# A change to a kernel

A Trainium2 kernel in raw Bass. Each change is traced through the code before it is run; then its result is given, and at the end why.

## The inputs

From the reference program:

~~~python
D_MODEL = 1024
BATCH = 1
SEQ = 512
DEPTH = 1
DEC_BATCH = 8
DEC_SEQ = 1
PAST_LEN = 4096
PAGE_SIZE = 128
D_A = D_MODEL
D_B = D_MODEL
D_C = D_MODEL
K_A = 3
K_B = 31
CHUNK = 128
C_GROUPS = 8
C_HEAD = D_C // C_GROUPS
N_BRANCH = 3
SPLIT_WIDTHS = (D_A, D_A, D_A, D_B, D_B, D_C, D_C, N_BRANCH * D_MODEL)
D_IN_TOTAL = 3 * D_A + 2 * D_B + 2 * D_C + N_BRANCH * D_MODEL
N_EXPERTS = 16
N_EXPERT_GROUPS = 4
EXPERTS_PER_GROUP = N_EXPERTS // N_EXPERT_GROUPS
TOP_K = 2
D_EXPERT = D_MODEL // 2
ALPHA = (2 * DEPTH) ** 0.25
BETA = (8 * DEPTH) ** -0.25
LN_EPS = 1e-5
kernel_name = 'parallel_conv_chunkmlp_moe_decode_step'
_drawn_inputs = setup_inputs
def setup_inputs(seed: int = 0) -> dict:
    key = jax.random.key(seed)
    ks = iter(jax.random.split(key, 40))
    f32 = jnp.float32
    def nrm(shape, scale):
        return jax.random.normal(next(ks), shape, f32) * scale
    return {
        'x_prompt': nrm((BATCH, SEQ, D_MODEL), 1.0),
        'x_sample': nrm((DEC_BATCH, DEC_SEQ, D_MODEL), 1.0),
        'state_conv_a': nrm((DEPTH, DEC_BATCH, K_A - 1, D_A), 1.0),
        'state_conv_b': nrm((DEPTH, DEC_BATCH, K_B - 1, D_B), 1.0),
        'w_in': nrm((DEPTH, D_MODEL, D_IN_TOTAL), D_MODEL ** -0.5),
        'conv_a_w': nrm((DEPTH, K_A, D_A), K_A ** -0.5),
        'w_a_out': nrm((DEPTH, D_A, D_MODEL), BETA * D_A ** -0.5),
        'conv_b_w': nrm((DEPTH, K_B, D_B), K_B ** -0.5),
        'conv_b_bias': nrm((DEPTH, D_B), 0.02),
        'norm_b_g': 1.0 + nrm((DEPTH, D_B), 0.1),
        'norm_b_b': nrm((DEPTH, D_B), 0.02),
        'w_b_out': nrm((DEPTH, D_B, D_MODEL), BETA * D_B ** -0.5),
        'v_norm_g': 1.0 + nrm((DEPTH, D_C), 0.1),
        'v_norm_b': nrm((DEPTH, D_C), 0.02),
        'w_spatial': nrm((DEPTH, C_GROUPS, CHUNK, CHUNK), CHUNK ** -0.5),
        'b_spatial': 1.0 + nrm((DEPTH, C_GROUPS, CHUNK), 0.1),
        'w_c_out': nrm((DEPTH, D_C, D_MODEL), BETA * D_C ** -0.5),
        'w_o': nrm((DEPTH, D_MODEL, D_MODEL), BETA * D_MODEL ** -0.5),
        'ln1_g': 1.0 + nrm((DEPTH, D_MODEL), 0.1),
        'ln1_b': nrm((DEPTH, D_MODEL), 0.02),
        'router_w': nrm((D_MODEL, N_EXPERTS), D_MODEL ** -0.5),
        'router_b': nrm((N_EXPERTS,), 0.01),
        'expert_w_gate': nrm((DEPTH, N_EXPERTS, D_MODEL, D_EXPERT), D_MODEL ** -0.5),
        'expert_w_up': nrm((DEPTH, N_EXPERTS, D_MODEL, D_EXPERT), D_MODEL ** -0.5),
        'expert_w_down': nrm((DEPTH, N_EXPERTS, D_EXPERT, D_MODEL), BETA * D_EXPERT ** -0.5),
        'ln2_g': 1.0 + nrm((DEPTH, D_MODEL), 0.1),
        'ln2_b': nrm((DEPTH, D_MODEL), 0.02),
    }
def setup_inputs(seed=0):
    import zlib
    import numpy as np
    out = dict(_drawn_inputs(seed))
    spreads = {}
    factors = {'norm_b_b': 8.0, 'v_norm_b': 2.778, 'ln2_b': 2.816, 'conv_b_bias': 3.829}
    for name, (base, spread) in spreads.items():
        noise = np.random.default_rng([zlib.crc32(name.encode()), seed]).standard_normal(out[name].shape)
        drawn = base * np.exp(spread * noise) if base else spread * noise
        out[name] = __import__('jax').numpy.asarray(drawn.astype(out[name].dtype))
    for name, factor in factors.items():
        out[name] = (out[name] * factor).astype(out[name].dtype)
    return out
~~~

## The kernel

This version passes the check below. Parts that the changes do not touch are left out, as marked.

~~~python
from contextlib import ExitStack, nullcontext
import concourse.bass as bass
from concourse import mybir
F32 = mybir.dt.float32
F32R = mybir.dt.float32r
BF16 = mybir.dt.bfloat16
I32 = mybir.dt.int32
ALU = mybir.AluOpType
ACT = mybir.ActivationFunctionType
AX = mybir.AxisListType
P = 128
D = 1024
KB = D // P
TP, TS = 512, 8
T = TP + TS
HALF = T // 2
NTB = 5
KA, KC = 3, 31
E, EF = 16, 512
# ... lines 20 to 25 left out
C = 96
PASSES = -(-T // C)
TURN = [PER_GROUP * (t % GROUPS) + t // GROUPS for t in range(E)]
EARLY = E - GROUPS
ALPHA = 2.0 ** 0.25
EPS = 1e-5
# ... lines 32 to 37 stand in the diff
N_GC = N_U + KB
N_GB = N_GC + 2 * KB
# ... lines 40 to 47 stand in the diff
DONE = {name: i + 1 for i, (name, _) in enumerate(ROUNDS)}
TILE = dict(ROUNDS)
BEFORE = {name: next((n for n, t in reversed(ROUNDS[:i]) if t == tile), None) for i, (name, tile) in enumerate(ROUNDS)}
class Tally:
    def __init__(self, eng, sem, start=0):
        self.eng, self.sem, self.base, self.n, self.var = eng, sem, start, 0, None
    def inc(self, ins):
        ins.then_inc(self.sem, 1)
        self.n += 1
    def value(self, lag=0):
        now = self.base + self.n - lag
        return now if self.var is None else self.var + now
    def wait(self, lag=0):
        self.eng.wait_ge(self.sem, self.value(lag))
    def enter(self, i, per):
        self.outer, self.per, self.var, self.n0 = self.n, per, i * per, self.n
    def leave(self, count):
        assert self.n - self.n0 == self.per, (self.n - self.n0, self.per)
        self.var, self.n = None, self.n0 + self.per * count
def rep(ap, axis, n):
    v = ap.unsqueeze(axis)
    shape = list(v.shape)
    shape[axis] = n
    return v.to_broadcast(shape)
def build(nc, x_prompt, x_sample, state_conv_a, state_conv_b, w_in, conv_a_w, w_a_out, conv_b_w, conv_b_bias,
# ... lines 73 to 85 left out
    with ExitStack() as ctx:
# ... lines 87 to 96 left out
        def place(name, where, shape, dt=F32, plus=0):
            return nc.alloc_sbuf_tensor_at(name, shape, dt, offset=at[where] + plus)
        def sb(name, shape, dt=F32):
            size = 1
            for n in shape[1:]:
                size *= n
            region(name, size * (2 if dt == BF16 else 4))
            return place(name, name, shape, dt)
        def sem(name):
            return ctx.enter_context(nc.semaphore(name))
        p_hi, p_lo = place("p_hi", "P_HI", [P, KB, T], F32R), place("p_lo", "P_LO", [P, KB, T], F32R)
        q_hi, q_lo = place("q_hi", "Q_HI", [P, KB, T], F32R), place("q_lo", "Q_LO", [P, KB, T], F32R)
        x_hi, x_lo = place("x_hi", "X_HI", [P, KB, T], F32R), place("x_lo", "X_LO", [P, KB, T], F32R)
        cb = place("cb", "CB", [P, KB, T])
        v = place("v", "V", [P, KB, T])
        m = place("m", "M", [P, KB, T])
        sig_b = place("sig_b", "V", [P, KB, T])
        vt = place("vt", "Q_HI", [P, 4, D])
# ... lines 115 to 121 stand in the diff
        x_tok = place("x_tok", "V", [P, 4, D])
        rows = place("rows", "M", [NROWS, D])
        xs_tok = place("xs_tok", "M", [TS, D], plus=D * 4)
        sb_tok = place("sb_tok", "M", [120, 2, D], plus=2 * D * 4)
# ... lines 126 to 143 left out
        b_pad = sb("b_pad", [P, KC - 1 + T])
        a_pad = sb("a_pad", [P, KA - 1 + T])
        acc_b = sb("acc_b", [P, T])
        acc_a = sb("acc_a", [P, T])
        par = sb("par", [P, KB * NROWS])
        bs = sb("bs", [P, KB, P])
        w00 = sb("w00", [P, KB])
# ... lines 151 to 158 stand in the diff
        std = sb("std", [P, T])
        sums_b = acc_b
        sums = acc_a
        eps_t = sb("eps_t", [P, 2])
        rw = sb("rw", [P, KB, E])
# ... lines 164 to 175 left out
        s_agg = sb("s_agg", [P, 4])
        s_max, s_sum, s_w1, s_w2, s_ps, s_t = (sb(f"s{i}", [P, NTB]) for i in range(6))
# ... lines 178 to 191 stand in the diff
        share_hi = place("share_hi", "Q_HI", [C, 4 * P], F32R, plus=NTB * D * 4 + 4 * C * 4)
        share_lo = place("share_lo", "Q_HI", [C, 4 * P], F32R, plus=NTB * D * 4 + 4 * C * 4 + 4 * P * 4)
        block_mean = place("block_mean", "acc_a", [P, P], plus=960)
        spread = place("spread", "acc_a", [TS, P], plus=960 + P * 4)
        y_out = place("y_out", "b_pad", [C, D], plus=6 * NTB * E * 4)
        u = place("u", "ws_t", [C, EF], plus=2016)
        u_hi = place("u_hi", "ev4", [P, FB, C], F32R, plus=C * 4)
        u_hi_last = place("u_hi_last", "ev0", [P, FB, C], F32R)
        u_lo_last = place("u_lo_last", "bs", [P, FB, C], F32R)
        u_lo = place("u_lo", "par", [P, FB, C], F32R)
        onehot = place("onehot", "acc_a", [P, NTB, C], BF16)
# ... lines 203 to 211 stand in the diff
        assert cursor[0] <= nc.sbuf_usable_end - 64, (cursor[0], nc.sbuf_usable_end)
        pr = [ctx.enter_context(nc.psum_tensor(f"pr{i}", [P, 2, 512], F32)) for i in range(2)]
        work = [ctx.enter_context(nc.psum_tensor(f"work{i}", [P, 2, 512], F32)) for i in range(2)]
        xs_in, rows_in, states_in, spatial_in, late_in = (sem(n) for n in ("xs_in", "rows_in", "states_in", "spatial_in", "late_in"))
        x_in = [sem(f"x_in{b}") for b in range(4)]
        const_ready, pool_chain = sem("const_ready"), sem("pool_chain")
        x_turned, x_rounded, x_split = sem("x_turned"), sem("x_rounded"), sem("x_split")
# ... lines 219 to 224 left out
        round_done = sem("round_done")
        dve_chain = sem("dve_chain")
        setup_done = sem("setup_done")
        summed = sem("summed")
        x_mean_ready, z_ready, sq_ready, zg_ready = (sem(n) for n in ("x_mean_ready", "z_ready", "sq_ready", "zg_ready"))
        wo_in = [sem(f"wo_in{j}") for j in range(4)]
        wo_centred, bias_ready, b_row_in = sem("wo_centred"), sem("bias_ready"), sem("b_row_in")
        tok_std = sem("tok_std")
        var_logits_mm = sem("var_logits_mm")
        centred = sem("centred")
        std_ready = sem("std_ready")
        std_used = sem("std_used")
        v_ready = sem("v_ready")
        tails_ready = sem("tails_ready")
        tails_out = sem("tails_out")
        vt_ready = sem("vt_ready")
        a_split, b_split, c_split, merged_split = sem("a_split"), sem("b_split"), sem("c_split"), sem("merged_split")
        conv_done = sem("conv_done")
# ... lines 243 to 264 left out
        class Pass:
            def __init__(self, tag):
# ... lines 267 to 270 left out
                self.hi = {k: sem(tag + f"{k}_hi") for k in MATRICES}
# ... lines 272 to 275 left out
                self.stored, self.half_stored, self.half_ready = sem(tag + "stored"), sem(tag + "half_stored"), sem(tag + "half_ready")
        first, further = Pass("first_"), Pass("more_")
# ... lines 278 to 285 stand in the diff
        def work_wait(eng, name):
            if BEFORE[name]:
                eng.wait_ge(*READ[BEFORE[name]])
# ... lines 289 to 308 left out
        def rounded(kind, i, last=False, opening=False, slots=None):
            return ring[:, RING_AT[slots or ("last" if last else kind + "0" if opening else kind)][i]]
        def before_chunk(ps, kind, i, t, last=False, second=False):
# ... lines 312 to 323 left out
        def _(sp):
            sp.dma_start(xs_tok[:], x_sample[:, 0, :]).then_inc(xs_in, 16)
            def load_x(b):
                sp.dma_start(x_tok[:, b, :], x_prompt[0, b * P:(b + 1) * P, :]).then_inc(x_in[b], 16)
# ... lines 328 to 349 left out
            def pairs(n0, gate, out_v):
                with sp.Fori(0, KB) as o:
                    load(0, o * 2 + n0, in_v, o * P + gate)
                    load(1, o * 2 + (n0 + 1), out_v, o * P)
            def singles(n0, view, col0):
                with sp.Fori(0, KB // 2) as i:
                    for s in range(2):
                        load(s, i * 2 + (n0 + s), view, i * 2 * P + (col0 + s * P))
            pairs(N_GA, G_A, a_out_v)
            singles(N_U, in_v, C_U)
            sp.dma_start(new_a_sample[0, :, 0:KA - 2, :], state_conv_a[0, :, 1:KA - 1, :]).then_inc(states_out, 16)
            sp.dma_start(new_b_sample[0, :, 0:KC - 2, :], state_conv_b[0, :, 1:KC - 1, :]).then_inc(states_out, 16)
# ... lines 362 to 380 left out
            def load_back():
                sp.dma_start(h_back[:, 0:4, :], h_rows[0:TP, :].rearrange("(b p) n -> p b n", p=P)).then_inc(back_in, 16)
                for i in range(2):
                    sp.dma_start(sh_back[:, i * (CS // 2):(i + 1) * (CS // 2)],
                                 h_rows[TP:T, :].rearrange("s (i c x) -> i s c x", i=2, x=CS // 2)[i]).then_inc(back_in, 16)
# ... lines 386 to 463 left out
        def _(pool):
            chain = Tally(pool, pool_chain)
# ... lines 466 to 492 left out
            pool.iota(c4[:].rearrange("p b (g i) -> p (b g) i", i=PER_GROUP), pattern=[[0, NTB * GROUPS], [-1, PER_GROUP]],
                      base=PER_GROUP, channel_multiplier=0, allow_small_or_imprecise_dtypes=True).then_inc(const_ready, 1)
# ... lines 495 to 504 left out
            pool.iota(iota, pattern=[[1, C]], base=1, channel_multiplier=0,
                      allow_small_or_imprecise_dtypes=True).then_inc(const_ready, 1)
# ... lines 507 to 531 left out
            chain.wait()
            chain.inc(pool.affine_select(out=spread[:], in_=spread[:], compare_op=ALU.is_ge, fill=0.0, base=0,
                                         pattern=[[1, P]], channel_multiplier=-rows_of))
            chain.wait()
# ... lines 536 to 538 left out
            chain.wait()
            chain.inc(pool.affine_select(out=block_mean[:].rearrange("p (s c) -> p s c", c=rows_of), in_=block_mean[:].rearrange("p (s c) -> p s c", c=rows_of),
                                         compare_op=ALU.is_ge, fill=0.0, base=0, pattern=[[-rows_of, TS], [0, rows_of]], channel_multiplier=1))
            chain.wait()
            pool.affine_select(out=block_mean[:].rearrange("p (s c) -> p s c", c=rows_of), in_=block_mean[:].rearrange("p (s c) -> p s c", c=rows_of),
                               compare_op=ALU.is_ge, fill=0.0, base=rows_of - 1, pattern=[[rows_of, TS], [0, rows_of]],
                               channel_multiplier=-1).then_inc(const_ready, 1)
# ... lines 546 to 581 left out
        def _(act):
            act.sem_inc(evacuated, 2)
            def round_w(slot, use, n):
                act.wait_ge(raw_in[slot], use * 16 + 16)
                act.wait_ge(proj_done, n + 1)
                for h in range(2):
                    k = slice(h * KB // 2, (h + 1) * KB // 2)
                    act.activation(w_hi[:, slot, k], raw[:, slot, k], ACT.Copy).then_inc(w_rounded, 1)
            def evacuate(n, src, out, func=ACT.Copy):
                act.wait_ge(proj_done, n + 3)
                act.activation(out, src[:, :, 0:HALF], func).then_inc(evacuated, 1)
            def halves(ap):
                return ap.rearrange("p (h t) -> p h t", h=2)
            act.wait_ge(x_turned, 1)
            act.activation(x_hi[:, :, TP:T], pr[1][:, 0, 0:KB * TS].rearrange("p (k s) -> p k s", s=TS), ACT.Copy).then_inc(x_rounded, 1)
            for b in range(4):
                if b == 3:
# ... lines 599 to 606 stand in the diff
                if r == 1:
                    act.dma_start(ws_nat[:], w_spatial[0].rearrange("g t s -> t g s")).then_inc(spatial_in, 16)
                if r == 2:
# ... lines 610 to 613 left out
                if r == 4:
                    act.dma_start(rw[:], router_w.rearrange("(k p) e -> p k e", p=P)).then_inc(late_in, 16)
                if r == 5:
                    act.dma_start(rb[:], router_b.partition_broadcast(P)).then_inc(late_in, 16)
            def column_block(j, with_loads=False):
                for r, (out, func, g) in enumerate(((halves(ev[0][:]), ACT.Sigmoid, 1), (halves(ev[1][:]), ACT.Copy, 1),
                                                    (None, ACT.Copy, 0), (halves(ev[2][:]), ACT.Copy, 2),
                                                    (halves(ev[3][:]), ACT.Copy, 2), (halves(ev[4][:]), ACT.Copy, 3))):
                    n = j * 6 + r
                    next_w(r % 2, j * 3 + r // 2, n)
# ... lines 624 to 629 stand in the diff
                    evacuate(n, pr[r % 2], out, func)
            column_block(0, with_loads=True)
            with act.Fori(1, KB) as j:
                column_block(j)
            def round_wo(i):
                act.wait_ge(proj_done, N_WO + i + 1)
                for h in range(2):
# ... lines 637 to 647 stand in the diff
                            n = i * 4 + (n0 + 2 * b + s)
                            if last and b and s:
                                round_wo(0)
                            else:
                                next_w(s, i * 2 + (n0 // 2 + b), n)
                            if s == 0:
                                act.wait_ge(gated, mm + 26)
                            evacuate(n, pr[s], halves(ev[2 * b + s][:]), ACT.Copy if s else ACT.Sigmoid)
# ... lines 656 to 661 stand in the diff
                        n = i * 2 + (n0 + s)
                        next_w(s, i + n0 // 2, n)
                        act.wait_ge(gated, i * 2 + (m0 + s + 26))
                        evacuate(n, pr[s], halves(ev[2 * s][:]))
            def root(name, k):
                act.wait_ge(round_done, DONE[name])
# ... lines 668 to 692 stand in the diff
            act.activation(agg[0:1, 0, 0:1], eps_t[0:1, 0:1], ACT.Sqrt)
            for i in range(KB):
# ... lines 695 to 699 left out
                act.activation(m[:, i, :], m[:, i, :], ACT.Copy, scale=par[:, i * NROWS + R_L1G:i * NROWS + R_L1G + 1]).then_inc(zg_ready, 1)
            def rounded_parts(ps, kind, s, use, t, free=(), last=False, chunks=range(CH), opening=False, second=False, slots=None):
                act.wait_ge(ps.landed[kind][s], use * 16 + 16)
                for i in chunks:
                    if i not in free:
                        act.wait_ge(*before_chunk(ps, "up" if slots == "up" else kind, i, t + (1 if slots == "up" else 0), last or slots == "down", second))
                    act.activation(rounded(kind, i, last, opening, slots), chunk(kind, s, i), ACT.Copy).then_inc(ps.hi[kind], 1)
# ... lines 707 to 715 left out
            act.activation(lg[0:E, :].rearrange("p (h t) -> p h t", h=2), pr[0][0:E, :, 0:HALF], ACT.Copy).then_inc(lg_ready, 1)
            act.wait_ge(logits_ready, 1)
            act.activation(probs[:], probs[:], ACT.Exp).then_inc(exp_ready, 1)
            def u_in_last(ps, t, part):
                act.wait_ge(ps.u_turned, t * 2 + 1 + part)
                act.activation(u_hi_last[:, part * FB // 2:(part + 1) * FB // 2].rearrange("p f t -> p (f t)"),
                               pr[1][:, 0, part * FB // 2 * C:(part + 1) * FB // 2 * C], ACT.Copy).then_inc(ps.u_hi_ready, 1)
            def tokens_in(ps, m, t):
                act.wait_ge(ps.turned, t + 2)
                act.activation(hs_hi[:, m % 2].rearrange("p (h k) t -> p h (k t)", h=2), work[0][:, :, 0:KB // 2 * C], ACT.Copy).then_inc(ps.hs_hi_ready, 1)
            def u_in(ps, t):
                act.wait_ge(ps.u_turned, t * 2 + 2)
                act.activation(u_hi[:].rearrange("p f t -> p (f t)"), pr[1][:, 0, 0:FB * C], ACT.Copy).then_inc(ps.u_hi_ready, 2)
            def rows_out(ps, t):
                act.wait_ge(ps.done["down"], t * CH + 2 * CH)
                act.wait_ge(ps.stored, t * 16 + 16)
                act.activation(y_out[:].rearrange("p (h n) -> p h n", h=2), work[1][0:C], ACT.Copy).then_inc(ps.y_ready, 1)
            def last_rows_out(ps, t, q, row0):
                x = E - 1
                for h in range(2):
                    cols = slice(h * D // 2, (h + 1) * D // 2)
                    act.wait_ge(ps.done["down"], t * CH + CH + 2 * (h + 1))
                    act.activation(y_last[:, cols], work[0][0:C, h, :], ACT.Copy).then_inc(ps.half_ready, 1)
                    if ps is first:
                        if h == 0:
                            act.wait_ge(end_mm, 2)
                            act.activation(share_hi[:], pr[1][0:C, 1, :], ACT.Copy).then_inc(end_act, 1)
                        act.activation(y_last_hi[:, cols], work[0][0:C, h, :], ACT.Copy).then_inc(end_act, 1)
                    act.wait_ge(ps.half_ready, q * 2 + (h + 1))
                    act.dma_start(y_rows[bass.ds(x * C + row0, C), cols], y_last[:, cols]).then_inc(ps.half_stored, 16)
# ... lines 746 to 809 left out
            def scaled(b):
                act.wait_ge(var_ready, (3, 5, 6)[b])
                act.activation(y_a[:, b, :], y_a[:, b, :], ACT.Copy, scale=agg[:, b % 2, 3:4]).then_inc(std2_ready, 1)
            def normalised():
# ... lines 814 to 816 left out
                act.activation(sz_in, sy_a, ACT.Copy).then_inc(end_act, 1)
# ... lines 818 to 820 left out
                act.activation(s_agg[:, 1:2], pr[0][:, 0, 2 * CS:2 * CS + 1], ACT.Copy, scale=-1.0).then_inc(end_act, 1)
# ... lines 822 to 844 left out
        def _(pe):
            pe.sem_inc(proj_done, 2)
            pe.wait_ge(const_ready, 1)
# ... lines 848 to 851 left out
            for b in range(4):
                pe.wait_ge(x_in[b], 16)
                if b == 1:
                    pe.wait_ge(x_split, 1)
# ... lines 856 to 858 left out
                if b == 3:
                    pe.wait_ge(x_split, 2)
                    for _ in range(10):
                        pe.transpose(pr[0][:, 0, 0:P], ident[:], ident[:])
            def setup_rows():
# ... lines 864 to 866 left out
                mm.then_inc(round_done, 1)
                pe.wait_ge(states_in, 16)
                for i in range(2):
                    work_wait(pe, f"sb{i}")
# ... lines 871 to 875 left out
                    mm.then_inc(round_done, 1)
            def setup_spatial():
                pe.wait_ge(const_ready, 3)
                pe.wait_ge(conv_done, KB)
                work_wait(pe, "ws0")
                for g in range(KB):
                    mm = pe.transpose(work[TILE["ws0"]][:, g // 4, g % 4 * P:(g % 4 + 1) * P], ws_nat[:, g, :], ident[:])
                mm.then_inc(round_done, 1)
            def project(slot, n, hi, lo, wait_free=True, ready=None):
                if wait_free:
                    pe.wait_ge(evacuated, n + 1)
                for k in range(KB):
                    if k % (KB // 2) == 0:
                        pe.wait_ge(w_split, n * 2 + (5 + k // (KB // 2)))
                    if ready is not None:
                        pe.wait_ge(ready, k + 1)
                    for w, x in ((w_hi, hi), (w_hi, lo), (w_lo, hi)):
                        for h in range(2):
                            mm = pe.matmul(pr[slot][:, h, 0:HALF], w[:, slot, k, :], x[:, k, h * HALF:(h + 1) * HALF],
                                           start=(k == 0 and w is w_hi and x is hi), stop=(k == KB - 1 and w is w_lo))
                mm.then_inc(proj_done, 1)
            def mean(name, z):
                work_wait(pe, name)
                for h in range(2):
                    mm = pe.matmul(work[TILE[name]][:, h, 0:HALF], mean_w[:], z[:, h * HALF:(h + 1) * HALF], start=True, stop=True)
                mm.then_inc(round_done, 1)
            def project_first():
                for h in range(2):
                    pe.wait_ge(x_split, 4 + h)
# ... lines 905 to 916 left out
            with pe.Fori(1, KB) as j:
                for r in range(6):
                    project(r % 2, j * 6 + r, x_hi, x_lo)
            def pairs(n0, count, hi, lo, ready):
                with pe.Fori(0, count) as o:
# ... lines 922 to 929 stand in the diff
            pe.wait_ge(const_ready, 2)
            pe.wait_ge(summed, 1)
            mean("meanV", sums)
            setup_spatial()
# ... lines 934 to 964 stand in the diff
                for i in range(2):
                    g = 2 * q + i
                    for c in range(4):
# ... lines 968 to 981 stand in the diff
                project(i % 2, N_WO + i, q_hi, q_lo, wait_free=i < 2, ready=None if i else merged_split)
            def logits(blocks):
                for k in blocks:
                    for h in range(2):
                        mm = pe.matmul(pr[0][0:E, h, 0:HALF], rw[:, k, :], m[:, k, h * HALF:(h + 1) * HALF],
                                       start=(k == 0), stop=(k == KB - 1))
                return mm
            def turn_rows(b):
                n = P if b < 4 else TS
                work_wait(pe, f"ht{b}")
                for k in range(KB):
                    mm = pe.transpose(work[TILE[f"ht{b}"]][0:n, k // 4, k % 4 * P:(k % 4 + 1) * P], m[:, k, b * P:b * P + n], ident[:])
                mm.then_inc(round_done, 1)
            pe.wait_ge(zg_ready, KB - 1)
            logits((0, 1))
            pe.wait_ge(summed, 5)
# ... lines 998 to 1018 left out
            pe.wait_ge(const_ready, 4)
            work_wait(pe, "pos")
# ... lines 1021 to 1026 left out
            mm.then_inc(round_done, 1)
# ... lines 1028 to 1046 left out
            def product(ps, kind, s, t, hi, lo, out, halves, last=False, chunks=range(CH), lo_waits=False, opening=False, slots=None):
# ... lines 1048 to 1112 left out
            def expert_pass(ps, n0):
# ... lines 1114 to 1152 left out
                if ps is first:
                    pe.wait_ge(const_ready, 6)
# ... lines 1155 to 1208 left out
        def _(dve):
            chain = Tally(dve, dve_chain)
            last = [chain]
            def do(ins, tally=chain):
                tally.inc(ins)
                last[0] = tally
            def settle():
                last[0].wait()
# ... lines 1217 to 1220 left out
            def to(s):
                return tallies[s]
            to_logits, to_mb, to_count, to_slots = (Tally(dve, s) for s in (logits_ready, mb_ready, count_ready, slots_ready))
            to_var, to_fin = (Tally(dve, s) for s in (var_ready, fin_ready))
            def col(k, r):
                return par[:, bass.ds(k * NROWS + r, 1)]
            def blk(t, k, a=0, b=T):
                return t[:, bass.ds(k, 1), a:b].rearrange("p o t -> p (o t)")
# ... lines 1229 to 1234 stand in the diff
            for b in range(4):
                dve.wait_ge(x_rounded, b + 2)
# ... lines 1237 to 1242 stand in the diff
                dve.wait_ge(round_done, DONE[f"sb{i}"])
                for q in range(2):
                    do(dve.tensor_copy(sb_t[:, 4 * i + 2 * q:4 * i + 2 * q + 2].rearrange("p k s c -> p (k s c)"),
                                       work[TILE[f"sb{i}"]][:, q, 0:480]), chain if q == 0 else to(setup_done))
            settle()
            par_k = par[:].rearrange("p (k r) -> p k r", r=NROWS)
# ... lines 1249 to 1258 left out
            def branches(j):
# ... lines 1260 to 1279 left out
                chain.wait(1)
                do(dve.tensor_tensor(blk(p_lo, j), acc_a[:], blk(p_hi, j).bitcast(F32), ALU.subtract), to(a_split))
                do(dve.tensor_scalar(conv_odd, b_pad[:, 1:1 + TP], col(j, R_CONVB + 1), None, ALU.mult))
                for k in range(2, KC - 1):
                    acc = conv_odd if k % 2 else conv_even
                    chain.wait(1)
                    do(dve.scalar_tensor_tensor(acc, b_pad[:, k:k + TP], col(j, R_CONVB + k), acc, ALU.mult, ALU.add))
                chain.wait(1)
# ... lines 1288 to 1301 left out
            def centre(name, z):
                dve.wait_ge(round_done, DONE[name])
# ... lines 1304 to 1317 left out
            def whiten(z, k):
                dve.wait_ge(std_ready, k)
                settle()
                do(dve.reciprocal(std[:], std[:]))
                settle()
                do(dve.tensor_tensor(z[:], z[:], rep(std[:], 1, KB), ALU.mult), to(std_used))
                settle()
            def affine(z, k, g, b, tally):
                do(dve.tensor_scalar(z[:, k, :], z[:, k, :], col(k, g), col(k, b), ALU.mult, ALU.add), tally)
            def merge(n0, o, b, how):
                dve.wait_ge(evacuated, o * 2 + (n0 + 1 + 3))
                gate, prod = ev[2 * b], ev[2 * b + 1]
                if how == "first":
                    do(dve.tensor_tensor(blk(m, o), gate[:], prod[:], ALU.mult), gates)
                    return
                do(dve.tensor_tensor(gate[:], gate[:], prod[:], ALU.mult))
                settle()
                do(dve.tensor_tensor(blk(m, o), blk(m, o), gate[:], ALU.add), gates)
                if how == "last":
                    settle()
                    split(blk(m, o), blk(q_hi, o), blk(q_lo, o), to(merged_split))
                    settle()
                    do(dve.scalar_tensor_tensor(blk(m, o), blk(x_hi, o).bitcast(F32), ALPHA, x_mean[:], ALU.mult, ALU.subtract))
                    settle()
                    do(dve.scalar_tensor_tensor(blk(m, o), blk(x_lo, o).bitcast(F32), ALPHA, blk(m, o), ALU.mult, ALU.add))
# ... lines 1343 to 1351 left out
            dve.wait_ge(round_done, DONE["ws0"])
            do(dve.tensor_copy(ws_t[:].rearrange("p (h g) t -> p h (g t)", h=2), work[TILE["ws0"]][:]), to(setup_done))
            squares(v, sq)
            sum_blocks(sq, sums, sq)
# ... lines 1356 to 1370 stand in the diff
                dve.wait_ge(round_done, DONE[f"sp{q}"])
                do(dve.tensor_tensor(v[:, 2 * q:2 * q + 2, 0:TP].rearrange("p g (c t) -> p g c t", c=4),
                                     work[TILE[f"sp{q}"]][:].rearrange("p g (c t) -> p g c t", c=4),
                                     rep(bs[:, 2 * q:2 * q + 2, :], 2, 4), ALU.add), to(spatial_read))
# ... lines 1375 to 1377 left out
            dve.wait_ge(tails_out, 80)
            for i in range(KB):
                dve.wait_ge(evacuated, N_U + i + 3)
# ... lines 1381 to 1400 left out
            def centre_weights(k):
                part, col_k = wo[k // 4][:, k % 4, :], w_mean[:, k:k + 1]
                do(dve.tensor_reduce(col_k, part, AX.X, ALU.add))
                settle()
                do(dve.tensor_scalar(col_k, col_k, 1.0 / D, None, ALU.mult))
# ... lines 1406 to 1415 stand in the diff
                if 3 <= o < 7:
                    dve.wait_ge(wo_in[o - 3], 32)
                    for k in (2 * o - 6, 2 * o - 5):
                        centre_weights(k)
            dve.wait_ge(round_done, DONE["biasL"])
            do(dve.scalar_tensor_tensor(b_logit[:], work[TILE["biasL"]][:, 0, 0:E], float(D), rb[:], ALU.mult, ALU.add), Tally(dve, bias_ready, 1))
# ... lines 1422 to 1438 left out
            def low_parts(ps, kind, s, t, chunks=range(CH), last=False, opening=False, slots=None):
                for i in chunks:
                    dve.wait_ge(ps.hi[kind], t * CH + (i + 1))
# ... lines 1442 to 1444 left out
            for b in range(NTB):
                n = P if b < 4 else TS
                dve.wait_ge(round_done, DONE[f"ht{b}"])
# ... lines 1448 to 1466 left out
            def behind(ins):
                chain.wait(1)
                do(ins())
            dve.wait_ge(const_ready, 4)
# ... lines 1471 to 1497 left out
            dve.wait_ge(round_done, DONE["pos"])
# ... lines 1499 to 1518 left out
            def take_ids(ps, m, t):
                dve.wait_ge(ps.ids_mm, t + 1)
                with nc.allow_low_precision(reason="whole numbers"):
                    dve.tensor_reduce(ids[:, m % 2:m % 2 + 1], pr[1][0:C, 1, 0:2], AX.X, ALU.add).then_inc(ps.ids_ready, 1)
            def tokens_low(ps, m, t):
                dve.wait_ge(ps.hs_hi_ready, t + 1)
                part = lambda x: x[:, m % 2].rearrange("p (h k) t -> p h (k t)", h=2)
                dve.tensor_tensor(part(hs_lo), work[0][:, :, 0:KB // 2 * C], part(hs_hi).bitcast(F32), ALU.subtract).then_inc(ps.hs_lo_ready, 1)
# ... lines 1527 to 1665 left out
            def partial(b, landed):
                dve.wait_ge(y_a_in[b], landed)
                to = y_a[:, b, :] if landed == 16 else z_tile[b][:].rearrange("p h t -> p (h t)")
# ... lines 1669 to 1781 left out
    for i, shape in enumerate(_OUTS):
# ... lines 1783 to 1786 left out
~~~

## The check

Each version is built for the chip and then run in the instruction-level simulator with its race detector on. The run must end, and the outputs must be finite and agree with the reference within bounds. A version can fail by a data race, a semaphore race, a deadlock, NaN or inf, wrong values, a read of memory that it has not written, or a refusal by the build. The simulator fills memory that was never written with NaN and refuses most reads of bytes that still belong to an earlier tile.

## Change 1, to the kernel above

~~~diff
--- before.py
+++ after.py
@@ -32,6 +32,7 @@
 A_BG, A_CG, A_H, B_VAL, B_GATE, C_U, C_V, G_A, G_B, G_C = (D * i for i in range(10))
 R_CONVB, R_CONVA, R_BIAS, R_NBG, R_NBB, R_VG, R_VB, R_L1G, R_L1B, R_STA = 0, 31, 34, 35, 36, 37, 38, 39, 40, 41
 NROWS = R_STA + 2 * TS
+N_TAIL = 38 + 10 + TS
 N_S1 = 0
 N_GA = N_S1 + 6 * KB
 N_U = N_GA + 2 * KB
@@ -40,8 +41,8 @@
 N_WO = N_GB + 2 * KB
 N_END = N_WO + KB
 ROUNDS = [("rows", 1), ("sb0", 0), ("sb1", 1), ("meanV", 0),
-          ("ws0", 1), ("varV", 1), ("meanB", 0), ("meanX", 0), ("varB", 1),
-          ("vt0", 0), ("vt1", 1), ("vt2", 0), ("vt3", 1), ("tailB", 0), ("tailA", 1), ("tailV", 0),
+          ("ws0", 1), ("varV", 1), ("meanB", 0), ("meanX", 0),
+          ("vt0", 1), ("vt1", 0), ("vt2", 1), ("vt3", 0), ("tails", 1), ("varB", 0),
           ("sp0", 1), ("sp1", 0), ("sp2", 1), ("sp3", 0),
           ("biasL", 0), ("ht0", 1), ("ht1", 0), ("ht2", 1), ("ht3", 0), ("ht4", 1),
           ("pos", 0)]
@@ -115,7 +116,7 @@
         sq = place("sq", "Q_LO", [P, KB, T])
         wo = [place("wo0", "CB", [P, KB // 2, D]), place("wo1", "V", [P, KB // 2, D])]
         b_row = place("b_row", "V", [P, D])
-        tails = place("tails", "Q_LO", [38, 3, D])
+        tails = place("tails", "P_HI", [N_TAIL, D])
         raw = place("raw", "RING", [P, 2, KB, P])
         w_hi = place("w_hi", "RING", [P, 2, KB, P], F32R, plus=2 * D * 4)
         w_lo = place("w_lo", "RING", [P, 2, KB, P], F32R, plus=4 * D * 4)
@@ -151,8 +152,9 @@
         ws_t = sb("ws_t", [P, KB, P])
         ident = sb("ident", [P, P])
         mean_w = sb("mean_w", [P, P])
-        tail_b = sb("tail_b", [P, KB, 38])
-        tail_a = sb("tail_a", [P, KB, 10])
+        tail_all = sb("tail_all", [P, KB, N_TAIL])
+        tail_b, tail_a, tail_v = tail_all[:, :, 0:38], tail_all[:, :, 38:48], tail_all[:, :, 48:N_TAIL]
+        x_sum = sb("x_sum", [P, NTB])
         samp_b = sb("samp_b", [P, KB, TS])
         samp_a = sb("samp_a", [P, KB, TS])
         samp_t = sb("samp_t", [P, KB, TS])
@@ -178,14 +180,14 @@
         slot_a, slot_b, slot_early, slot_ready = (sb(n, [P, NTB], I32) for n in ("slot_a", "slot_b", "slot_early", "slot_ready"))
         ids = sb("ids", [C, 2], I32)
         count_i = sb("count_i", [P, 1], I32)
-        h_tok = [place("h_tok0", "tail_b", [P, D]), place("h_tok1", "RING", [P, D], plus=5 * D * 4),
+        h_tok = [place("h_tok0", "tail_all", [P, D]), place("h_tok1", "RING", [P, D], plus=5 * D * 4),
                  place("h_tok2", "bs", [P, D]), place("h_tok3", "ws_t", [P, D]), place("h_tok4", "ev0", [TS, D])]
         hs_hi = place("hs_hi", "ev0", [P, 2, KB, C], F32R)
         hs_lo = place("hs_lo", "bs", [P, 2, KB, C], F32R)
         silu = place("silu", "ev3", [C, EF])
-        hs = place("hs", "tail_b", [C, D])
+        hs = place("hs", "tail_all", [C, D])
         hs_second = place("hs_second", "b_pad", [C, D], plus=6 * NTB * E * 4)
-        y_last = place("y_last", "tail_b", [C, D])
+        y_last = place("y_last", "tail_all", [C, D])
         y_last_hi = place("y_last_hi", "Q_HI", [C, D], F32R, plus=2 * WB)
         y_last_lo = place("y_last_lo", "Q_HI", [C, D], F32R, plus=2 * WB + D * 4)
         share_tok = place("share_tok", "Q_HI", [P, 4, C], plus=NTB * D * 4)
@@ -203,9 +205,10 @@
         iota = ev[4][:, 0:C]
         lg = ev[3]
         x_mean = ev[4]
-        mean_r = sb("mean_r", [P, P], F32R)
+        x_spread = place("x_spread", "b_pad", [P, NTB, P])
         w_mean = sb("w_mean", [P, KB])
         rw_b = place("rw_b", "acc_b", [P, KB, E])
+        rw_s = place("rw_s", "acc_b", [P, E], plus=KB * E * 4)
         b_logit = sb("b_logit", [P, E])
         r_tok = sb("r_tok", [P, NTB])
         agg = sb("agg", [P, 2, 4])
@@ -278,8 +281,8 @@
         block = ctx.enter_context(nc.Block())
         READ = {"rows": (setup_done, 1), "sb0": (setup_done, 2), "sb1": (setup_done, 3),
                 "ws0": (setup_done, 4), "meanV": (centred, 1), "varV": (std_ready, 1),
-                "meanB": (centred, 2), "varB": (std_ready, 2), "meanX": (x_mean_ready, 1), "biasL": (bias_ready, 2),
-                "tailB": (tails_ready, 1), "tailA": (tails_ready, 2), "tailV": (tails_ready, 3)}
+                "meanB": (centred, 2), "varB": (std_ready, 2), "meanX": (x_mean_ready, 2), "biasL": (bias_ready, 2),
+                "tails": (tails_ready, 1)}
         READ.update({f"vt{c}": (vt_ready, c + 1) for c in range(4)})
         READ.update({f"sp{q}": (spatial_read, q + 1) for q in range(4)})
         READ.update({f"ht{b}": (h_tok_ready, b + 1) for b in range(NTB)})
@@ -599,8 +602,6 @@
                     round_w(0, 0, 0)
                 act.wait_ge(x_turned, b + 2)
                 act.activation(x_hi[:, :, b * P:(b + 1) * P], x_tile[b][:].rearrange("p h (k t) -> p (h k) t", t=P), ACT.Copy).then_inc(x_rounded, 1)
-            act.wait_ge(const_ready, 2)
-            act.activation(mean_r[:], mean_w[:], ACT.Copy).then_inc(x_rounded, 1)
             def next_w(s, use, n):
                 round_w(1 - s, use if s == 0 else use + 1, n + 1)
             def late_load(r):
@@ -624,6 +625,8 @@
                     if with_loads:
                         late_load(r)
                     if out is None:
+                        if with_loads:
+                            act.wait_ge(x_split, 7)
                         out = v[:, bass.ds(j, 1), :].rearrange("p o (h t) -> p (o h) t", h=2)
                     else:
                         act.wait_ge(gated, j * 3 + g)
@@ -637,11 +640,11 @@
                     k = slice(h * KB // 2, (h + 1) * KB // 2)
                     act.wait_ge(wo_centred, KB // 2 * (h + 1))
                     act.activation(w_hi[:, i % 2, k], wo[h][:, :, i * P:(i + 1) * P], ACT.Copy).then_inc(w_rounded, 1)
-            def gate_pairs(n0, m0, count, with_b=False, last=False):
+            def gate_pairs(n0, m0, count, with_b=False, last=False, between=None):
                 if last:
                     gate_pairs(n0, m0, count - 2)
                     n0, m0 = n0 + 2 * count - 4, m0 + count - 2
-                with (nullcontext(0) if last else act.Fori(0, count // 2)) as i:
+                with (nullcontext(0) if last or between else act.Fori(0, count // 2)) as i:
                     for b in range(2):
                         mm = i * 2 + (m0 + b)
                         for s in range(2):
@@ -656,6 +659,8 @@
                         if with_b:
                             act.wait_ge(b_normed, i * 2 + (b + 1))
                             act.activation(sig_b[:, bass.ds(i * 2 + b, 1), :], cb[:, bass.ds(i * 2 + b, 1), :], ACT.Sigmoid).then_inc(b_sig, 1)
+                        if between and b == 0:
+                            between()
             def singles(n0, m0, count):
                 with act.Fori(0, count // 2) as i:
                     for s in range(2):
@@ -668,25 +673,29 @@
                 if k:
                     act.wait_ge(std_used, k)
                 act.activation(halves(std[:]), work[TILE[name]][:, :, 0:HALF], ACT.Sqrt, bias=eps_t[:, 0:1]).then_inc(std_ready, 1)
+            def spread_mean():
+                root("varV", 0)
+                act.wait_ge(x_split, 7)
+                act.wait_ge(conv_done, KB)
+                act.activation(x_spread[:], rep(x_sum[:], 2, P), ACT.Copy, scale=ALPHA / D).then_inc(x_rounded, 1)
             gate_pairs(N_GA, 0, 4)
-            gate_pairs(N_GA + 8, 4, 2)
-            root("varV", 0)
+            gate_pairs(N_GA + 8, 4, 2, between=spread_mean)
             gate_pairs(N_GA + 12, 6, 2)
             act.wait_ge(round_done, DONE["meanX"])
-            act.activation(halves(x_mean[:]), work[TILE["meanX"]][:, :, 0:HALF], ACT.Copy, scale=ALPHA).then_inc(x_mean_ready, 1)
-            root("varB", 1)
+            act.activation(x_mean[:, 0:TP], work[TILE["meanX"]][:, 0, :], ACT.Copy).then_inc(x_mean_ready, 1)
+            act.activation(x_mean[:, TP:T], work[TILE["meanX"]][:, 1, 0:TS], ACT.Copy).then_inc(x_mean_ready, 1)
             for c in range(4):
                 act.wait_ge(round_done, DONE[f"vt{c}"])
                 act.activation(vt[:, c, :].rearrange("p (h t) -> p h t", h=2), work[TILE[f"vt{c}"]][:], ACT.Copy).then_inc(vt_ready, 1)
-            for i, (name, k) in enumerate((("tailB", 38), ("tailA", 10), ("tailV", 8))):
-                act.wait_ge(round_done, DONE[name])
-                act.activation(tails[0:k, i, :].rearrange("p (h t) -> p h t", h=2), work[TILE[name]][0:k], ACT.Copy).then_inc(tails_ready, 1)
-            act.wait_ge(tails_ready, 3)
-            act.dma_start(new_b_prompt[0, 0], tails[0:30, 0, :]).then_inc(tails_out, 16)
-            act.dma_start(new_b_sample[0, :, KC - 2, :], tails[30:38, 0, :]).then_inc(tails_out, 16)
-            act.dma_start(new_a_prompt[0, 0], tails[0:2, 1, :]).then_inc(tails_out, 16)
-            act.dma_start(new_a_sample[0, :, KA - 2, :], tails[2:10, 1, :]).then_inc(tails_out, 16)
-            act.dma_start(new_v_sample[0, :, 0, :], tails[0:8, 2, :]).then_inc(tails_out, 16)
+            act.wait_ge(round_done, DONE["tails"])
+            act.activation(tails[:].rearrange("p (h t) -> p h t", h=2), work[TILE["tails"]][0:N_TAIL], ACT.Copy).then_inc(tails_ready, 1)
+            root("varB", 1)
+            act.wait_ge(tails_ready, 1)
+            act.dma_start(new_b_prompt[0, 0], tails[0:30]).then_inc(tails_out, 16)
+            act.dma_start(new_b_sample[0, :, KC - 2, :], tails[30:38]).then_inc(tails_out, 16)
+            act.dma_start(new_a_prompt[0, 0], tails[38:40]).then_inc(tails_out, 16)
+            act.dma_start(new_a_sample[0, :, KA - 2, :], tails[40:48]).then_inc(tails_out, 16)
+            act.dma_start(new_v_sample[0, :, 0, :], tails[48:56]).then_inc(tails_out, 16)
             singles(N_U, 8, 8)
             gate_pairs(N_GC, 16, 8, with_b=True)
             gate_pairs(N_GB, 24, 8, last=True)
@@ -922,8 +931,8 @@
                     project(0, o * 2 + n0, x_hi, x_lo)
                     pe.wait_ge(ready, KB)
                     project(1, o * 2 + (n0 + 1), hi, lo)
-            def singles(n0, hi, lo):
-                with pe.Fori(0, KB // 2) as i:
+            def singles(n0, count, hi, lo):
+                with pe.Fori(0, count) as i:
                     for s in range(2):
                         project(s, i * 2 + (n0 + s), hi, lo)
             pairs(N_GA, 3, p_hi, p_lo, a_split)
@@ -934,31 +943,30 @@
             pairs(N_GA + 6, 2, p_hi, p_lo, a_split)
             pe.wait_ge(summed, 2)
             mean("varV", sums)
+            pairs(N_GA + 10, 1, p_hi, p_lo, a_split)
             pe.wait_ge(summed, 3)
             mean("meanB", sums_b)
-            pairs(N_GA + 10, 3, p_hi, p_lo, a_split)
+            pairs(N_GA + 12, 2, p_hi, p_lo, a_split)
             pe.wait_ge(x_rounded, 6)
             work_wait(pe, "meanX")
-            for k in range(KB):
-                for x in (x_hi, x_lo):
-                    for h in range(2):
-                        mm = pe.matmul(work[TILE["meanX"]][:, h, 0:HALF], mean_r[:], x[:, k, h * HALF:(h + 1) * HALF],
-                                       start=(k == 0 and x is x_hi), stop=(k == KB - 1 and x is x_lo))
-            mm.then_inc(round_done, 1)
-            pe.wait_ge(summed, 4)
-            mean("varB", sums)
+            for b in range(4):
+                pe.transpose(work[TILE["meanX"]][:, 0, b * P:(b + 1) * P], x_spread[:, b, :], ident[:])
+            pe.transpose(work[TILE["meanX"]][:, 1, 0:TS], x_spread[0:TS, 4, :], ident[0:TS, 0:TS]).then_inc(round_done, 1)
             pe.wait_ge(v_ready, KB)
             for c in range(4):
                 work_wait(pe, f"vt{c}")
                 for g in range(KB):
                     mm = pe.transpose(work[TILE[f"vt{c}"]][:, g // 4, g % 4 * P:(g % 4 + 1) * P], v[:, g, c * P:(c + 1) * P], ident[:])
                 mm.then_inc(round_done, 1)
-            for name, src in (("tailB", tail_b[:]), ("tailA", tail_a[:]), ("tailV", v[:, :, TP:T])):
-                work_wait(pe, name)
-                k = src.shape[2]
-                for g in range(KB):
-                    mm = pe.transpose(work[TILE[name]][0:k, g // 4, g % 4 * P:(g % 4 + 1) * P], src[:, g, :], ident[:])
-                mm.then_inc(round_done, 1)
+            pe.wait_ge(v_ready, KB + 1)
+            work_wait(pe, "tails")
+            for g in range(KB):
+                mm = pe.transpose(work[TILE["tails"]][0:N_TAIL, g // 4, g % 4 * P:(g % 4 + 1) * P], tail_all[:, g, :], ident[:])
+            mm.then_inc(round_done, 1)
+            pe.wait_ge(summed, 4)
+            mean("varB", sums)
+            project(0, N_U, x_hi, x_lo)
+            project(1, N_U + 1, x_hi, x_lo)
             pe.wait_ge(vt_ready, 4)
             for q in range(4):
                 work_wait(pe, f"sp{q}")
@@ -968,14 +976,12 @@
                         mm = pe.matmul(work[TILE[f"sp{q}"]][:, i, c * P:(c + 1) * P], vt[:, c, g * P:(g + 1) * P], ws_t[:, g, :],
                                        start=True, stop=True)
                 mm.then_inc(round_done, 1)
-            singles(N_U, x_hi, x_lo)
+            singles(N_U + 2, KB // 2 - 1, x_hi, x_lo)
             pairs(N_GC, KB, q_hi, q_lo, c_split)
             pairs(N_GB, KB, p_hi, p_lo, b_split)
             pe.wait_ge(bias_ready, 1)
             work_wait(pe, "biasL")
-            for k in range(KB):
-                mm = pe.matmul(work[TILE["biasL"]][:, 0, 0:E], mean_w[:], rw_b[:, k, :], start=(k == 0), stop=(k == KB - 1))
-            mm.then_inc(round_done, 1)
+            pe.matmul(work[TILE["biasL"]][:, 0, 0:E], mean_w[:], rw_s[:], start=True, stop=True).then_inc(round_done, 1)
             for i in range(KB):
                 if i >= 2:
                     pe.wait_ge(z_ready, i - 1)
@@ -1229,6 +1235,7 @@
             do(dve.memset(b_pad[:, 0:KC - 1], 0.0))
             do(dve.memset(a_pad[:, 0:KA - 1], 0.0))
             do(dve.memset(mb[:], 0.0))
+            do(dve.memset(x_sum[:], 0.0))
             dve.wait_ge(x_rounded, 1)
             do(dve.tensor_tensor(x_lo[:, :, TP:T], pr[1][:, 0, 0:KB * TS].rearrange("p (k s) -> p k s", s=TS),
                                  x_hi[:, :, TP:T].bitcast(F32), ALU.subtract), to(x_split))
@@ -1237,6 +1244,9 @@
                 block_b = slice(b * P, (b + 1) * P)
                 do(dve.tensor_tensor(x_lo[:, :, block_b], x_tile[b][:].rearrange("p h (k t) -> p (h k) t", t=P),
                                      x_hi[:, :, block_b].bitcast(F32), ALU.subtract), to(x_split))
+            settle()
+            do(dve.tensor_reduce(x_sum[:, 0:4], x_tok[:], AX.X, ALU.add), to(x_split))
+            do(dve.tensor_reduce(x_sum[0:TS, 4:5], xs_tok[:], AX.X, ALU.add), to(x_split))
             dve.wait_ge(round_done, DONE["rows"])
             do(dve.tensor_copy(par[:], work[1][:, 0, 0:KB * NROWS]), to(setup_done))
             for i in range(2):
@@ -1356,15 +1366,17 @@
             merge(N_GA, 3, 1, "first")
             sum_blocks(cb, sums_b, sq)
             merge(N_GA, 4, 0, "first")
+            whiten(v, 1)
+            merge(N_GA, 5, 1, "first")
+            for k in range(KB):
+                affine(v, k, R_VG, R_VB, to(v_ready))
+            settle()
+            do(dve.tensor_copy(tail_v, v[:, :, TP:T]), to(v_ready))
             centre("meanB", cb)
             squares(cb, sq)
+            merge(N_GA, 6, 0, "first")
             dve.wait_ge(round_done, DONE["varV"])
             sum_blocks(sq, sums, sq)
-            merge(N_GA, 5, 1, "first")
-            whiten(v, 1)
-            for k in range(KB):
-                affine(v, k, R_VG, R_VB, to(v_ready))
-            merge(N_GA, 6, 0, "first")
             merge(N_GA, 7, 1, "first")
             whiten(cb, 2)
             for q in range(4):
@@ -1406,10 +1418,13 @@
                 settle()
                 dve.tensor_scalar(part, part, col_k, None, ALU.subtract).then_inc(wo_centred, 1)
             dve.wait_ge(late_in, 32)
-            dve.tensor_tensor(rw_b[:], rw[:], par_k[:, :, R_L1B:R_L1B + 1].to_broadcast([P, KB, E]), ALU.mult).then_inc(bias_ready, 1)
+            do(dve.tensor_tensor(rw_b[:], rw[:], par_k[:, :, R_L1B:R_L1B + 1].to_broadcast([P, KB, E]), ALU.mult))
+            settle()
+            do(dve.tensor_reduce(rw_s[:], rw_b[:].rearrange("p k e -> p e k"), AX.X, ALU.add), Tally(dve, bias_ready))
+            last[0] = chain
+            dve.wait_ge(x_mean_ready, 2)
             do(dve.memset(r_tok[:], 1.0))
             do(dve.memset(probs[:], 0.0))
-            dve.wait_ge(x_mean_ready, 1)
             for o in range(KB):
                 merge(N_GB, o, o % 2, "last")
                 settle()
~~~

### Trace

1. Hunks in order.
 - `N_TAIL` = 38+10+8 = 56.
 - `ROUNDS`: `varB` moves after the vt rounds, the three tail rounds become `tails`, and tiles swap.
 - `tails` moves from `Q_LO` to `P_HI`, 4096 B.
 - `tail_all` replaces `tail_b`/`tail_a`; `x_sum` is new.
 - `h_tok0`, `hs`, `y_last` re-anchor on `tail_all`.
 - `mean_r` goes; `x_spread` at `b_pad` and `rw_s` at `acc_b`+512 are new.
 - `READ`: `meanX` now at 2, `tails` at `tails_ready` 1.
 - ACT: `mean_r` copy and its `const_ready` wait removed; `x_split` 7 wait; `between`; `spread_mean`; two `x_mean` copies; one tails copy.
 - PE: `pairs` regrouped, five transposes for `meanX`, one tail round, `N_U` and `N_U + 1` hoisted, one `biasL` matmul.
 - DVE: `x_sum`, earlier whitening of v, `tail_v`, `rw_s`, moved `x_mean_ready` wait.

2. Round order. PE issues meanV, ws0, varV, meanB, meanX, vt0..3, tails, varB, sp0..3, biasL, and `DONE` lists the same order. Tile predecessors: vt0 (tile 1) follows varV, `std_ready` 1. meanX (0) follows meanB, `centred` 2. vt1 (0) follows meanX, `x_mean_ready` 2, after both ACT reads. vt2 follows vt0, vt3 follows vt1. tails (1) follows vt2, `vt_ready` 3. varB (0) follows vt3, `vt_ready` 4. sp0 (1) follows tails, `tails_ready` 1. sp1 (0) follows varB, `std_ready` 2. sp2 and sp3 follow sp0 and sp1. biasL follows sp3, ht0 follows sp2. Every reader is covered, so no PSUM overlap of PE and ACT or DVE.

3. Does `tails` in `P_HI` overwrite live `p_hi`? Its copy waits `round_done` of tails, behind all `pairs(N_GA...)` matmuls on PE; the Trainium skill's TensorE page says matmuls complete in program order. The next `p_hi` contents, for `b_split`, belong to the phase after `tails_out` 80; the exact writing lines are left out. `sq` in `Q_LO` is now free of tails, which matters since `squares(cb, sq)` sits near them.

4. `tail_all` columns: 0:38 and 38:48 keep their old writers under slice names; 48:56 come from `tail_v`. DVE does eight affines (`v_ready` 8), `settle()`, then the copy (9). PE waits `KB + 1` before transposing. All 56 rows are written. DMA slices 0:30, 30:38, 38:40, 40:48, 48:56 match 30, 8, 2, 8, 8 rows, and five DMAs give 80.

5. `tail_all` overlays. 4096 B from its start formerly covered 1216+320+768 = 2304 B and then 1792 B of `std`. Now it covers 1792+about 32+768, then about 1500 B of `std`. Nothing past `std` (2080 B) is touched. Space change is +256+about 32−512, a saving.

6. `x_sum`. Memset, then `x_split` counts 1 (sample) and 2..5 (blocks). `settle()` waits 5, then the reduces give 6 and 7 into disjoint columns. Inputs: `x_tok` and `xs_tok` landed before PE's transposes, which precede `x_turned` and `x_rounded`, which DVE waited. The memset is earlier on the same queue and the `x_split` 5 wait is on a later instruction's completion; the skill gives VectorE as strict FIFO. Does anything overwrite `x_tok`? `v` shares V, and its first evacuation waits `x_split` 7. Later j follow on ACT. `xs_tok` in M is overwritten by DVE's own merges, far later. PE waits of 1, 2, 4, 5 keep their meaning.

7. Loss of ACT's `const_ready` 2 wait: does `eps_t` still precede `root`? `root("varV", 0)` waits `round_done`, behind PE's `const_ready` 2 and DVE's `summed` 2, so that path remains. `x_rounded` still totals 6, the sixth now being `x_spread`.

8. `x_spread`: 5·128·4 = 2560 B from `b_pad` (2200 B, padded to 2208), so 352 B of `a_pad` too. ACT waits `conv_done` KB; the incrementing line is left out, but the name and its KB count fit the last convolution. Could a later writer hit it before PE reads? `probs` is one candidate: its memset now stands after `dve.wait_ge(x_mean_ready, 2)`, behind PE's transposes. The placement of Pool's `c4` is left out and is not decided here.
 Meaning: `rep(x_sum[:], 2, P)` gives [128,5,128]; transposing block b puts the sum of token bP+p in column p on every partition. The sample takes 8 rows with an 8x8 identity into [128,8]. Rows 8.. of column 4 are zero by the memset, hence finite. Scale ALPHA/D gives ALPHA·mean, what `merge` "last" subtracts. Copies fill 0:512 and 512:520. A stride-0 input on ACT is an ordinary later-dim step.

9. Deadlock trace, GA phase. `gated` starts so that the gate of merge mm waits merge mm−2 (27+mm−1 = mm+26). ACT: m=4 (needs merge 2), root varV, spread, m=5 (merge 3), m=6 (merge 4), m=7 (merge 5). The `between` variant uses `nullcontext(0)`, so i=0 and n = 56..59, with ints throughout.
 PE: pairs 3 and 4, varV, pair 5. Project 58 needs evacuation 56, done by ACT before the root; its weights are rounded at ACT step 57, also before it.
 DVE: merge 3, sum of cb (3), merge 4, `whiten(v, 1)` on the root, merge 5, affines, tail copy, `centre("meanB")`. meanB needs `summed` 3 and pair 5 only, so it arrives. Then squares, merge 6 (PE pair 6 after meanB, ACT gate on merge 4), `summed` 4, merge 7. DVE waits varV before rewriting `sums`. No cycle.

10. After GA. ACT: meanX, vt0..3, tails, root varB. PE supplies them in that order: meanX needs `centred` 2 and `x_rounded` 6; vt0 needs `v_ready` 8; varB needs `summed` 4 and `vt_ready` 4. `root("varB", 1)` waits `std_used` 1 from `whiten(v, 1)`. `whiten(cb, 2)` waits `std_ready` 2. All are met.

11. Hoisted projections. 64 needs evacuations through 62, done before meanX; weights 64 are rounded at ACT step 63. Weights 65 are rounded at ACT's singles step 64, after root varB, which PE signalled before project 64. ACT singles 64 and 65 wait `gated` 34 and 35 (merges 6 and 7), both before DVE's spatial adds. Step 66 rounds weights 67 and then waits `gated` 36, DVE's first u product after sp; PE reaches sp after 65 without it. `singles(N_U + 2, 3)` covers 66..71, and slots keep parity.

12. `biasL`: `rw_b`, settle, reduce over k into `rw_s` (64 B inside `acc_b`, past 512 B), `bias_ready` 1. PE read `sums_b` for meanB before `centre` passed on DVE. One matmul with `mean_w` equals the old sum of eight, scaled by D later as before. `b_logit` still raises 2. Setting `last[0] = chain` weakens no settle here, since the memsets that follow set it too; PE reads `rw_s` behind `bias_ready`.

13. Weighing. The riskiest access is `x_spread` over `b_pad` and `a_pad`; `act.wait_ge(conv_done, KB)` closes it before, and the moved `dve.wait_ge(x_mean_ready, 2)` after, as far as the printed lines show. The reordered rounds show no cycle, count mismatch or missing reader. The remaining doubt is an unseen overlay of `b_pad`. A pass is forecast.

Verdict before the run: it passes the check (chance of passing: 85 in 100).

### Result

The version passed the check. It also gave the right result on a Trainium2 chip.

## Why change 1 passed

A near version failed with a data race:

~~~text
RaceCondition: Single-core race (core 0)
WRITE(tails_64) without proper synchronization with prior op READ(sq_60) which is DVE instruction #411, but this WRITE is only synchronized with DVE instructions through #406.
Prior Instruction I-9509 : DVE TensorTensor wait:S[dve_chain]>=337 out=[dt.float32@acc_a_105_set:[[520, 128], [1, 520]]] in=[dt.float32@sq_60_set:[[4160, 128], [1, 520]], dt.float32@sq_60_set+520:[[4160, 128], [1, 520]]] op=AluOpType.add  update:S[summed]++1
[cut]
~~~

From that version to this one:

~~~diff
--- before.py
+++ after.py
@@ -117,5 +117,5 @@
         wo = [place("wo0", "CB", [P, KB // 2, D]), place("wo1", "V", [P, KB // 2, D])]
         b_row = place("b_row", "V", [P, D])
-        tails = place("tails", "Q_LO", [N_TAIL, D])
+        tails = place("tails", "P_HI", [N_TAIL, D])
         raw = place("raw", "RING", [P, 2, KB, P])
         w_hi = place("w_hi", "RING", [P, 2, KB, P], F32R, plus=2 * D * 4)
~~~

The place most easily broken is the home of `tails`. ACT's copy into it waits only on `DONE["tails"]`. PE issues that round after `pe.wait_ge(v_ready, KB + 1)`, and its `pe.wait_ge(summed, 4)` comes after it, before `varB`. DVE raises `v_ready` to 9 first and only then runs `squares(cb, sq)` and `sum_blocks(sq, sums, sq)`. So nothing makes the copy wait for those reads of `sq`, which lies in `Q_LO`.

The near version put `tails` in `Q_LO`. The message names WRITE `tails_64` against READ `sq_60` by DVE instruction #411, an add into `acc_a` that raises `summed`. Since `sums = acc_a`, this is likely the last add of that later `sum_blocks`; the write was ordered only through #406.

`tails = place("tails", "P_HI", [N_TAIL, D])` removes the overlap. The `p_hi` matmuls of all the `N_GA` pairs precede the tails round on PE, and the TensorE skill page says matmuls complete in program order. `dve.wait_ge(tails_out, 80)` holds back later DVE work; the next write of `p_hi` is not printed.

The deciding rule, from the code and the message: ACT is ordered only after DVE work that its waits reach.

The trace in hindsight. The forecast was right. Step 3 decided it: it closed `P_HI` with PE's order and noted that `sq` in `Q_LO` "is now free of tails". It did not spell out that the tails round precedes PE's wait for `summed` 4, the ordering gap that the near version hit, and step 13 ranked `x_spread` as riskier.



Steps 3 and 8 rested partly on left-out lines: the next writers of `p_hi`, the increment of `conv_done`, and the places of `probs` and `c4`. The start value of `gated` in step 9 was inferred from its waits. The pass, with the race detector on, settles the overlay of `b_pad` and the reordered rounds for the simulator; the separate chip run gave right results.

To carry over. When rounds are reordered so that an evacuation no longer follows a reduction's semaphore, check every buffer that the evacuation's target shares bytes with, and whether the waits on that path reach the buffer's last reader on the other engine.
